# A change to a kernel

A Trainium2 kernel in Tile. Each change is traced through the code before it is run; then its result is given, and at the end why.

## The inputs

From the reference program:

~~~python
D_MODEL = 1024
BATCH = 1
SEQ = 1024
DEPTH = 1
CHUNK = 64
Q_BLOCK = 128
GMLP_BLOCK = 128
A_GROUPS = 4
A_GDIM = 64
A_WIDTH = A_GROUPS * A_GDIM
B_HEADS = 4
B_QK_DIM = 64
B_V_DIM = 2 * B_QK_DIM
B_WIDTH = B_HEADS * B_V_DIM
C_HEADS = 4
C_HEAD_DIM = 64
C_WIDTH = C_HEADS * C_HEAD_DIM
IDX_HEADS = 8
IDX_DIM = 32
TOPK_MAX = 256
MIX_WIDTH = A_WIDTH + B_WIDTH + C_WIDTH
FFN_HIDDEN = -(-8 * D_MODEL // (3 * 256)) * 256
OFF_A_U = 0
OFF_A_V = OFF_A_U + A_WIDTH
OFF_B_Q = OFF_A_V + A_WIDTH
OFF_B_K = OFF_B_Q + B_HEADS * 2 * B_QK_DIM
OFF_B_V = OFF_B_K + B_HEADS * 2 * B_QK_DIM
OFF_C_Q = OFF_B_V + B_WIDTH
OFF_C_K = OFF_C_Q + C_WIDTH
OFF_C_V = OFF_C_K + C_WIDTH
OFF_I_Q = OFF_C_V + C_WIDTH
OFF_I_K = OFF_I_Q + IDX_HEADS * IDX_DIM
OFF_I_W = OFF_I_K + IDX_DIM
IN_WIDTH = OFF_I_W + IDX_HEADS
DEEPNORM_ALPHA = (2 * DEPTH) ** 0.25
DEEPNORM_BETA = (8 * DEPTH) ** -0.25
LN_EPS = 1e-5
kernel_name = 'hybrid_gmlp_diffattn_dsa_deepnorm'
_drawn_inputs = setup_inputs
def setup_inputs(seed: int = 0) -> dict:
    key = jax.random.key(seed)
    ks = jax.random.split(key, 20)
    f32 = jnp.float32
    nrm = lambda k, shape: jax.random.normal(k, shape, dtype=f32)
    return {
        'x': nrm(ks[0], (BATCH, SEQ, D_MODEL)),
        'w_in': nrm(ks[1], (DEPTH, D_MODEL, IN_WIDTH)) * D_MODEL ** -0.5,
        'gmlp_w_s': nrm(ks[2], (DEPTH, A_GROUPS, GMLP_BLOCK, GMLP_BLOCK)) * GMLP_BLOCK ** -0.5,
        'gmlp_b_s': 1.0 + 0.1 * nrm(ks[3], (DEPTH, A_GROUPS, GMLP_BLOCK)),
        'gmlp_ln_g': 1.0 + 0.05 * nrm(ks[4], (DEPTH, A_GROUPS, A_GDIM)),
        'gmlp_ln_b': 0.02 * nrm(ks[5], (DEPTH, A_GROUPS, A_GDIM)),
        'lam_q1': 0.1 * nrm(ks[6], (DEPTH, B_QK_DIM)),
        'lam_k1': 0.1 * nrm(ks[7], (DEPTH, B_QK_DIM)),
        'lam_q2': 0.1 * nrm(ks[8], (DEPTH, B_QK_DIM)),
        'lam_k2': 0.1 * nrm(ks[9], (DEPTH, B_QK_DIM)),
        'diff_subln_g': 1.0 + 0.05 * nrm(ks[10], (DEPTH, B_V_DIM)),
        'w_out': nrm(ks[11], (DEPTH, MIX_WIDTH, D_MODEL)) * MIX_WIDTH ** -0.5 * DEEPNORM_BETA,
        'ln1_g': 1.0 + 0.05 * nrm(ks[12], (DEPTH, D_MODEL)),
        'ln1_b': 0.02 * nrm(ks[13], (DEPTH, D_MODEL)),
        'w_gu': nrm(ks[14], (DEPTH, D_MODEL, 2 * FFN_HIDDEN)) * D_MODEL ** -0.5,
        'w_down': nrm(ks[15], (DEPTH, FFN_HIDDEN, D_MODEL)) * FFN_HIDDEN ** -0.5 * DEEPNORM_BETA,
        'ln2_g': 1.0 + 0.05 * nrm(ks[16], (DEPTH, D_MODEL)),
        'ln2_b': 0.02 * nrm(ks[17], (DEPTH, D_MODEL)),
    }
def setup_inputs(seed=0):
    import zlib
    import numpy as np
    out = dict(_drawn_inputs(seed))
    spreads = {}
    factors = {'gmlp_b_s': 3.781,
     'gmlp_ln_g': 8.0,
     'gmlp_ln_b': 37.243,
     'lam_q1': 200.0,
     'lam_k1': 2.678,
     'lam_k2': 200.0,
     'diff_subln_g': 3.55,
     'ln2_b': 2.881}
    for name, (base, spread) in spreads.items():
        noise = np.random.default_rng([zlib.crc32(name.encode()), seed]).standard_normal(out[name].shape)
        drawn = base * np.exp(spread * noise) if base else spread * noise
        out[name] = jnp.asarray(drawn.astype(out[name].dtype))
    for name, factor in factors.items():
        out[name] = (out[name] * factor).astype(out[name].dtype)
    return out
~~~

## The kernel

This version passes the check below. Parts that the changes do not touch are left out, as marked.

~~~python
import math
from contextlib import ExitStack
import concourse.bass as bass
import concourse.tile as tile
from concourse import mybir
from concourse.masks import make_identity
from concourse._compat import with_exitstack
F32 = mybir.dt.float32
F32R = mybir.dt.float32r
BF16 = mybir.dt.bfloat16
I32 = mybir.dt.int32
U16 = mybir.dt.uint16
AF = mybir.ActivationFunctionType
OP = mybir.AluOpType
AX = mybir.AxisListType
P = 128
S = 1024
DM = 1024
NT = S // P
KC = DM // P
FF = 2816
NF = FF // P
G = 2
B_Q, B_K, B_V = 512, 1024, 1536
C_Q, C_K, C_V = 2048, 2304, 2560
I_Q, I_K, I_W = 2816, 3072, 3104
IN_W = 3112
NH = 4
SLOPES = [2.0 ** (-2.0 * (h + 1)) for h in range(NH)]
TOPK = 256
ALPHA = 2.0 ** 0.25
LAM_INIT = 0.8 - 0.6 * math.exp(0.0)
EPS = 1e-5
BIG = 3.0e38
GC = math.sqrt(2.0 / math.pi)
ACT_BLOCKS = [5, 6, 7]
NPLAIN = 2
LASTN = 6
FILL_ORDER = ["v0", "b0", "b1", "b2", "v2", "b3", "vc", "c0", "g", "c1"]
INDEX_FILLS = [(11, 1), (6, 1), (13, 1), (8, 1), (2, 1), (8, 1)]
FIRST_FILL = 1
GMLP_ORDER = ["uv", "u", "u", "u", "v", "v", "vs", "vs", "s", "s"]
UNITS = [
# ... lines 44 to 51 left out
FILLS = [
# ... lines 53 to 60 left out
STEPS_A = [
# ... lines 62 to 69 left out
STEPS_D = [
# ... lines 71 to 78 left out
SELECT_AFTER = {25: [2], 30: [3, 4], 34: [6, 5], 40: [7]}
SEL_BLOCKS = [2, 3, 4, 5, 6, 7]
def pieces(n):
    r = []
    o = 0
    while o < n:
        w = min(512, n - o)
        if 0 < n - o - w < 256:
            w = n - o - 256
        r.append((o, max(w, 256)))
        o += w
    return r
# ... lines 91 to 96 left out
):
# ... lines 98 to 101 left out
    wgu = w_gu[0].rearrange("(k p) f -> p k f", p=P)
    wdn = w_down[0]
    pool = ctx.enter_context(tc.tile_pool(name="pool", bufs=1))
    psum = ctx.enter_context(tc.tile_pool(name="psum", bufs=2, space=bass.MemoryType.PSUM))
    dram = ctx.enter_context(tc.tile_pool(name="dram", bufs=1, space=bass.MemoryType.DRAM))
    def tl(tag, bufs, name, shape=(P, 1024), dt=F32):
        b = bufs
        n = math.prod(shape[1:])
        if tag in ("big", "sc", "at", "o") or n % 1024 == 0:
            return pool.tile(list(shape), dt, tag=tag, bufs=b, name=name)
        t = pool.tile([P, 1024], dt, tag=tag, bufs=b, name=name)[0:shape[0], 0:n]
        return t if len(shape) == 2 else t.rearrange("p (a b) -> p a b", a=shape[1])
    def st(name, shape=(P, 1024), dt=F32R):
        return tl("st", 11, name, shape, dt)
    def pp(name, shape=(P, 1024), dt=F32):
        return tl("p", 5, name, shape, dt)
    def vt(name, shape=(P, 4, 256)):
        return tl("v", 3, name, shape)
    def big(name):
        return tl("big", 4, name, (P, KC, 512), F32R)
    def small(name, w=1, dt=F32, bufs=5):
        return pool.tile([P, w], dt, tag=f"s_{name}", bufs=bufs, name=name)
    def ps_mm(name):
        return psum.tile([P, 512], F32, tag="mm", bufs=2, name=name)
    def ps_tr(name):
        return psum.tile([P, 512], F32, tag="tr", bufs=2, name=name)
    def ps_qk(name):
        return psum.tile([P, 512], F32, tag="qk", bufs=3, name=name)
    def ps_av(name):
        return psum.tile([P, 512], F32, tag="av", bufs=1, name=name)
    def f(ap):
        return ap.bitcast(F32)
    V, A, GP = nc.vector, nc.scalar, nc.gpsimd
    ENG = {"v": V, "g": GP, "a": A}
    def sub(eng, o, a, b):
        eng.tensor_tensor(o, a, b, OP.subtract)
    def rawload(src, name, shape):
        raw = tl("raw", 2, f"raw_{name}", shape)
        nc.sync.dma_start(raw, src)
        return raw
    def wsplit(raw, name, shape, lo_eng, hi=None, lo=None):
        if hi is None:
            hi = tl("hi", 3, f"hi_{name}", shape, F32R)
            lo = tl("lo", 3, f"lo_{name}", shape, F32R)
        if lo_eng is GP:
            GP.tensor_scalar(hi, raw, 1.0, 1.0, op0=OP.mult, op1=OP.mult)
        else:
            A.activation(hi, raw, AF.Copy)
        sub(lo_eng, lo, raw, f(hi))
        return hi, lo
    def wload(src, name, shape, lo_eng, hi=None, lo=None):
        return wsplit(rawload(src, name, shape), name, shape, lo_eng, hi, lo)
    def mm3(ps, lh, ll, rh, rl, first, last):
        nc.tensor.matmul(ps, lh, rh, start=first, stop=False)
        nc.tensor.matmul(ps, lh, rl, start=False, stop=False)
        nc.tensor.matmul(ps, ll, rh, start=False, stop=last)
    def row_bcast(vec, n):
        return bass.AP(tensor=vec.tensor, offset=vec.offset, ap=[[0, P], [1, n]])
    ident = pool.tile([P, P], F32, name="ident")
    make_identity(nc, ident)
    mhalf = pool.tile([P, 8], F32, name="mhalf")
    V.memset(mhalf, -0.5)
    def rsqrt(o, var, eps, w, pre=None):
        t = small(f"rv{w}", w)
        if pre is None:
            V.tensor_scalar(t, var, eps, None, op0=OP.add)
        else:
            V.tensor_scalar(t, var, pre, eps, op0=OP.mult, op1=OP.add)
        GP.tensor_tensor(o, t, mhalf[:, 0:w], OP.pow)
    xTh = [big(f"xTh{i}") for i in range(2)]
    xTl = [big(f"xTl{i}") for i in range(2)]
    def transpose_split(src, th, tl_, col, wide=False, n=KC):
        for q in range(0, n, 4):
            w = min(4, n - q)
            ps = (ps_qk if wide else ps_tr)("pst")
            for j in range(w):
                nc.tensor.transpose(ps[:, j * P:(j + 1) * P], src[:, (q + j) * P:(q + j + 1) * P], ident)
            v = ps[:, 0:w * P].rearrange("p (a b) -> p a b", a=w)
            o = th[:, q:q + w, col:col + P]
            A.activation(o, v, AF.Copy)
            sub(V, tl_[:, q:q + w, col:col + P], v, f(o))
    MK = 72
    xr = []
    rk = tl("raw", 2, "raw_ik", (P, KC, MK))
    for t in range(NT):
# ... lines 187 to 191 left out
        if t == 4:
            riq = [rawload(win[:, :, I_Q:I_Q + P], "iq0", [P, KC, P])]
    def proj_t(wh, wl, m, half, w0=0, w=512):
        ps = ps_mm("psp")
        for k in range(KC):
            mm3(ps[0:m, w0:w0 + w], wh[:, k, 0:m], wl[:, k, 0:m],
                xTh[half][:, k, w0:w0 + w], xTl[half][:, k, w0:w0 + w], k == 0, k == KC - 1)
        return ps
    def load_xt(h):
        for t in range(4 * h, 4 * h + 4):
            transpose_split(xr[t], xTh[h], xTl[h], (t % 4) * P, t % 2 == 0)
    kst = st("kst")
    iwT = pp("iwT", (8, S))
    def proj_ik(half):
        ps = proj_t(ikh, ikl, MK, half)
        sl = slice(half * 512, half * 512 + 512)
        A.activation(kst[0:64, sl], ps[0:64], AF.Copy)
        sub(V, kst[64:128, sl], ps[0:64], f(kst[0:64, sl]))
        V.tensor_scalar(iwT[:, sl], ps[64:72], 0.0625, None, op0=OP.mult)
    def proj_iq(c, half):
        w0, w = ((256, 256), (0, 512))[half]
        ps = proj_t(*iqw[c], P, half, w0, w)
        o = half * 512 + w0 - 256
        A.activation(hq[c][:, o:o + w], ps[:, w0:w0 + w], AF.Copy)
        sub(V, lq[c][:, o:o + w], ps[:, w0:w0 + w], f(hq[c][:, o:o + w]))
    iqw, hq, lq = [], [], []
    def load_iq(c):
        if c == 1:
            riq.append(rawload(win[:, :, I_Q + P:I_Q + 2 * P], "iq1", [P, KC, P]))
        iqw.append(wsplit(riq[c], f"iq{c}", [P, KC, P], V))
        hq.append(st(f"hq{c}", (P, 768)))
        lq.append(st(f"lq{c}", (P, 768)))
# ... lines 224 to 231 left out
    dist = tl("dist", 1, "dist")
    di = pp("di", dt=I32)
    GP.iota(di, pattern=[[-1, S]], base=896, channel_multiplier=1)
# ... lines 235 to 239 left out
    iw = pool.tile([P, NT, 8], F32, name="iw")
# ... lines 241 to 245 left out
    qd = [dram.tile([4, 2, 32, 768], F32, name=f"qd{c}") for c in range(2)]
# ... lines 247 to 267 left out
        V.tensor_reduce(out=r, in_=ta, axis=AX.X, op=OP.add)
# ... lines 269 to 272 left out
    V.tensor_scalar(neglam, neglam, LAM_INIT, None, op0=OP.subtract)
    subg = pool.tile([P, P], F32, name="subg")
    nc.sync.dma_start(subg, row_bcast(sub_g, P))
    V.tensor_scalar(subg, subg, 1.0 - LAM_INIT, None, op0=OP.mult)
    def proj_n(col, evac):
        ws = [wload(win[:, g * 4:(g + 1) * 4, col:col + 256], f"n{col}_{g}", [P, 4, 256], GP) for g in range(2)]
        yield
        for t in range(0, NT, 2):
            ps = ps_mm("psn")
            for r in range(2):
                sl = slice((t % 4 + r) * P, (t % 4 + r) * P + P)
                o = ps[:, 256 * r:256 * r + 256]
                for k in range(KC):
                    wh, wl = ws[k // 4]
                    mm3(o, xTh[t // 4][:, k, sl], xTl[t // 4][:, k, sl],
                        wh[:, k % 4], wl[:, k % 4], k == 0, k == KC - 1)
            evac(t, ps)
            yield
    def values(col, name, tiles):
        def ev(t, ps):
            v = ps.rearrange("p (a b) -> p a b", a=2)
            for m in range(2):
                if t == 0:
                    tiles.append(vt(f"{name}{m}", (P, NT, P)))
                A.activation(tiles[m][:, t:t + 2], v[:, :, m * P:m * P + P], AF.Copy)
        return proj_n(col, ev)
    mixd = [dram.tile([P, DM], F32, name=f"mixd{i}") for i in range(NT)]
    hd = [dram.tile([P, 2, S], F32, name=f"hd{i}") for i in range(NF // 2)]
    x1d = [dram.tile([P, DM], F32, name=f"x1d{i}") for i in range(NT)]
    sc_all = tl("sc", 1, "sc_all", (P, 4224))
    SC = {}
    o = 0
# ... lines 305 to 344 left out
        def gelu2(ps, dst=None):
            tt = st("g1", (P, 2, 512), F32)
            t0, t1 = tt[:, 0], tt[:, 1]
            A.activation(t0, ps, AF.Copy)
            A.activation(t1, t0, AF.Square, scale=math.sqrt(0.044715 * GC))
            V.scalar_tensor_tensor(t1, t1, GC, t0, op0=OP.add, op1=OP.mult)
            A.activation(t1, t1, AF.Tanh)
            V.scalar_tensor_tensor(t1 if dst is None else dst, t1, 1.0, t0, op0=OP.add, op1=OP.mult)
            return t0, t1
# ... lines 354 to 356 left out
        def q8(ap):
            return ap.rearrange("p (g c) -> p g c", g=8)
# ... lines 359 to 374 left out
        def spatial():
            t, t1 = held.pop(0)
            sg = ps_tr("sg")
            t3, s3 = t1.rearrange("p (r c) -> p r c", r=2), sg.rearrange("p (r c) -> p r c", r=2)
            for g in range(4):
                c = slice(64 * g, 64 * g + 64)
                nc.tensor.matmul(s3[:, :, c], env['wst'][:, g], t3[:, :, c], start=True, stop=True)
            b4 = env['bs'][:, None, :, None].to_broadcast([P, 2, 4, 64])
            V.tensor_tensor(t1.rearrange("p (r g c) -> p r g c", r=2, g=4), sg.rearrange("p (r g c) -> p r g c", r=2, g=4), b4, OP.add)
            V.scalar_tensor_tensor(t1, t1, 0.5, us[t // 4][:, (t // 2) % 2], op0=OP.mult, op1=OP.mult)
            for r in range(2):
                nc.sync.dma_start(mixd[t + r][:, 0:256], t1[:, 256 * r:256 * r + 256])
        def ev_u(t, ps):
            gelu2(ps, us[t // 4][:, (t // 2) % 2])
        def both():
            gv, gu = proj_n(256, ev_v), proj_n(0, ev_u)
            next(gu)
            yield
            prep()
            for step in GMLP_ORDER:
                for o in step:
                    if o == "s":
                        spatial()
                    else:
                        next(gv if o == "v" else gu)
                yield
        return both()
    ACT_B = ACT_BLOCKS
    DVE_B = [i for i in SEL_BLOCKS if i not in ACT_B]
    nbl = {"a": len(ACT_B), "d": len(DVE_B)}
    NB = nbl["a"]
    keys = {}
    for e in "da":
        keys[e] = pool.tile([P, nbl[e]], I32, name=f"key_{e}")
        V.memset(keys[e], 0)
    lim = pool.tile([P, NB], F32, name="lim")
    for j, i in enumerate(ACT_B):
        V.memset(lim[:, j:j + 1], 2.0 * (TOPK - 0.25) - P * (i + 1))
    junk2 = pool.tile([P, 2, S], BF16, name="junk2")
    junk, junk_a = junk2[:, 0], junk2[:, 1]
    zero = pool.tile([P, len(SEL_BLOCKS)], I32, name="zero")
    V.memset(zero, 0)
    flips, half = {}, {}
    def as_float(dst, k, e):
        t = small(f"bt_{e}", nbl[e], I32, 2)
        V.tensor_scalar(t, k, 31, 0x7FFFFFFF, op0=OP.arith_shift_right, op1=OP.bitwise_and)
        V.scalar_tensor_tensor(dst, k, -1, t, op0=OP.bitwise_xor, op1=OP.bitwise_xor)
    def upper_halves():
        free, t = 0, None
        for i in sorted(DVE_B, key=lambda i: (i == 2, -i)):
            n = P * (i + 1)
            if free < n:
                t, free = st(f"half{i}", (P, 2048), BF16), 2048
            half[i] = t[:, 2048 - free:2048 - free + n]
            free -= n
            V.tensor_copy(half[i], SC[i].bitcast(BF16)[:, 1::2])
    def count_half(th, cnt, dt):
        for j, i in enumerate(DVE_B):
            V.tensor_scalar(junk[:, 0:P * (i + 1)], half[i].bitcast(dt), th[:, j:j + 1], None,
                            op0=OP.is_ge, op1=OP.add, accum_out=cnt[:, j:j + 1])
    low = {}
# ... lines 436 to 439 left out
        sg = small("sgn", nb, F32, 1)
        V.tensor_copy(sg, key)
        V.tensor_scalar(sg, sg, 0.0, None, op0=OP.is_ge)
        off = small("off", nb, F32, 1)
        V.tensor_scalar(off, sg, 65535.0, None, op0=OP.mult)
# ... lines 445 to 457 left out
    def bisect_low(b):
        nb, lk = nbl["d"], low["key"]
        cand = small("cand", nb, F32, 2)
        cnt = small("cnt_d", nb, F32, 2)
        V.tensor_scalar(cand, lk, float(1 << b), None, op0=OP.add)
        count_half(cand, cnt, U16)
        V.tensor_tensor(cnt, cnt, low["need"], OP.is_ge)
        V.scalar_tensor_tensor(lk, cnt, float(1 << b), lk, op0=OP.mult, op1=OP.add)
        if b == 0:
            li = small("lowi", nb, I32, 1)
            V.tensor_copy(li, lk)
            V.tensor_tensor(keys["d"], keys["d"], li, OP.bitwise_or)
    def bisect(b, e):
# ... lines 471 to 492 left out
        V.scalar_tensor_tensor(key, fl, b, key, op0=OP.logical_shift_left, op1=OP.bitwise_or)
        if b == 31:
            m = pool.tile([P, nbl[e]], I32, name=f"flip_{e}")
# ... lines 496 to 500 left out
        lo = small("nlo", NB, I32, 1)
        hi = small("nhi", NB, I32, 1)
        ca = small("nca", NB, I32, 1)
        V.tensor_scalar(lo, key, 0xFFFF, None, op0=OP.bitwise_and)
        V.tensor_scalar(lo, lo, 1, None, op0=OP.add)
        V.tensor_scalar(hi, key, 16, 0xFFFF, op0=OP.logical_shift_right, op1=OP.bitwise_and)
        V.tensor_scalar(ca, lo, 16, None, op0=OP.logical_shift_right)
        V.tensor_tensor(hi, hi, ca, OP.add)
        V.tensor_scalar(lo, lo, 0xFFFF, None, op0=OP.bitwise_and)
        nxt = small("nxt", NB, I32, 1)
        V.scalar_tensor_tensor(nxt, hi, 16, lo, op0=OP.logical_shift_left, op1=OP.bitwise_or)
# ... lines 512 to 522 left out
    def select(i):
# ... lines 524 to 526 left out
        if e not in thrs:
            thrs[e] = pool.tile([P, nbl[e]], I32, name=f"thr_{e}")
            as_float(thrs[e], keys[e], e)
        n = P * (i + 1)
        th = f(thrs[e])[:, j:j + 1]
# ... lines 532 to 534 left out
        V.tensor_scalar(eq, SC[i], th, None, op0=OP.is_gt, op1=OP.add, accum_out=nj)
        V.tensor_scalar(nj, nj, -1.0, float(TOPK), op0=OP.mult, op1=OP.add)
        V.tensor_scalar(eq, SC[i], th, None, op0=OP.is_equal)
        V.tensor_tensor_scan(cum, eq, eq, 0.0, OP.add, OP.bypass)
        V.scalar_tensor_tensor(eq, cum, nj, eq, op0=OP.is_gt, op1=OP.mult)
        V.scalar_tensor_tensor(eq, SC[i], th, eq, op0=OP.is_lt, op1=OP.add)
        V.scalar_tensor_tensor(SC[i], eq, -BIG, dist[:, S - n:S], op0=OP.mult, op1=OP.min)
    def q_stacks(col, scales, name, res):
        wh, wl = wload(win[:, :, col:col + P], name, [P, KC, P], GP)
        yield
# ... lines 545 to 547 left out
        for half in range(2):
# ... lines 549 to 552 left out
            V.scalar_tensor_tensor(q0[64:128, sl], ps[0:64], scales[0], f(q0[0:64, sl]), op0=OP.mult, op1=OP.subtract)
            V.scalar_tensor_tensor(q1[0:64, sl], ps[64:128], scales[1], f(q1[64:128, sl]), op0=OP.mult, op1=OP.subtract)
            yield
    def k_stacks(col, name, rh, rl):
        wh, wl = wload(win[:, :, col:col + P], name, [P, KC, P], GP)
        yield
        kh = [st(f"{name}_h{m}") for m in range(2)]
        kl = st(f"{name}_l")
        rh += kh
        rl += [kl[0:64], kl[64:128]]
        for half in range(2):
            ps = proj_t(wh, wl, P, half)
            sl = slice(half * 512, half * 512 + 512)
            for m in range(2):
                a = slice(64 * m, 64 * m + 64)
                b = slice(64 - 64 * m, 128 - 64 * m)
                A.activation(kh[m][a, sl], ps[a], AF.Copy)
                sub(V, kl[a, sl], ps[a], f(kh[m][a, sl]))
                nc.sync.dma_start(f(kh[m][b, sl]), f(kh[m][a, sl]))
            yield
    def prob_tiles(i, c):
        if c * (i + 1) <= KC:
            t = pp("pt")
            return [t[:, j * P * (i + 1):(j + 1) * P * (i + 1)] for j in range(c)]
        return [pp("pt") for _ in range(c)]
    def softmax(i, m, q, kh, kl, bias, slope, p):
# ... lines 579 to 581 left out
        for o, w in pieces(n):
            ps = ps_qk("psq")
            nc.tensor.matmul(ps[:, 0:w], q[:, i * P:(i + 1) * P], kh[:, o:o + w], start=True, stop=False)
            nc.tensor.matmul(ps[:, 0:w], q[64 * m:64 * m + 64, i * P:(i + 1) * P], kl[:, o:o + w], start=False, stop=True)
            w = min(w, n - o)
            prev = BIG if nm is None else nm
            nm = small(f"nm{o}")
            V.tensor_tensor_reduce(out=p[:, o:o + w], in0=ps[:, 0:w], in1=bias[:, o:o + w], scale=-slope, scalar=prev,
                                   op0=OP.add, op1=OP.min, accum_out=nm)
        A.activation(p[:, 0:n], p[:, 0:n], AF.Exp, bias=nm, scale=-1.0, accum_out=sm)
        return p, sm
    def prio(n):
        return tc.high_priority(n)
    def attend(i, a, vsl, ps):
        nk = i + 1
        for j0 in range(0, nk, 4):
            jn = min(4, nk - j0)
            pt = ps_tr("psa")
            for j in range(jn):
                nc.tensor.transpose(pt[:, j * P:(j + 1) * P], a[:, (j0 + j) * P:(j0 + j + 1) * P], ident)
            at = tl("at", 3, "at", (P, 512))
            A.activation(at[:, 0:jn * P], pt[:, 0:jn * P], AF.Copy)
            for j in range(jn):
                nc.tensor.matmul(ps, at[:, j * P:(j + 1) * P], vsl(j0 + j), start=(j0 + j == 0), stop=(j0 + j == nk - 1))
    def diff_unit(h, i, qs, kh, kl, vb):
        n = P * (i + 1)
        bias = dist[:, S - n:S]
        p1, p2 = prob_tiles(i, 2)
        _, s1 = softmax(i, 0, qs[0], kh[0], kl[0], bias, SLOPES[h], p1)
        _, s2 = softmax(i, 1, qs[1], kh[1], kl[1], bias, SLOPES[h], p2)
# ... lines 612 to 618 left out
        ps = ps_av("pso")
# ... lines 620 to 624 left out
        rsqrt(rs, ss, EPS, 1, pre=1.0 / P)
# ... lines 626 to 628 left out
    bits = {e: list(range(31, -1, -1)) for e in "ad"}
    def bisect_steps(e, n):
        for _ in range(min(n, len(bits[e]))):
            bisect(bits[e].pop(0), e)
            if e == "a" and not bits[e]:
                settle()
    def run(gen, n=100):
        for _ in range(n):
            if next(gen, 0) == 0:
                break
    def stream(gens):
        gens = list(gens)
        for j, g in enumerate(gens):
            if j == 0:
                run(g, 1)
            k = 0
            for _ in g:
                k += 1
                if k == 1 and j + 1 < len(gens):
                    run(gens[j + 1], 1)
                yield
    def heads(qcol, kcol, scales, name):
        r = ([], [], [])
        return r, [q_stacks(qcol, scales, f"{name}q", r[0]), k_stacks(kcol, f"{name}k", r[1], r[2])]
# ... lines 653 to 659 left out
    def flag(name, g):
        for k, _ in enumerate(g):
            made[name] = k
            yield
# ... lines 664 to 668 left out
    def ensure(qk, v, u):
        while min(made.get(qk + "q", 0), made.get(qk + "k", 0)) < 1 + u // 4 or made.get(v, 0) < 1 + u // 2:
            next(fill)
# ... lines 672 to 677 left out
    def scale_rows(o, r, e):
        if e == "a":
            A.activation(o, o, AF.Copy, scale=r)
        else:
            ENG[e].tensor_scalar(o, o, r, 1.0, op0=OP.mult, op1=OP.mult)
    def copy(o, src, e):
        if e == "a":
            A.activation(o, src, AF.Copy)
        else:
            ENG[e].tensor_copy(o, src)
    def dsa_pair(c, i):
        n = P * (i + 1)
        bias = SC[i] if i in SC else dist[:, S - n:S]
        q, kh, kl = hc[c]
        ps = ps_av("psc")[:, 0:P]
# ... lines 693 to 698 left out
        for j0 in range(0, nk, 4):
            jn = min(4, nk - j0)
            at = []
            for m in range(2):
                pt = ps_tr("psa")
                for j in range(jn):
                    nc.tensor.transpose(pt[:, j * P:(j + 1) * P], pr[m][:, (j0 + j) * P:(j0 + j + 1) * P], ident)
                at.append(tl("at", 3, "at", (P, 512)))
                copy(at[m][:, 0:jn * P], pt[:, 0:jn * P], "av"[m])
            for j in range(jn):
                for m in range(2):
                    hs = slice(64 * m, 64 * m + 64)
                    nc.tensor.matmul(ps[hs], vc[c][:, j0 + j, hs], at[m][:, j * P:(j + 1) * P],
                                     start=(j0 + j == 0), stop=(j0 + j == nk - 1))
        oc = tl("o", 4, "oc", (P, P))
        copy(oc, ps, "a")
        nc.sync.dma_start(mixd[i][:, 768 + c * P:768 + (c + 1) * P], oc)
    def layer_norm(z, gt, bt, eps, mode, parts=1):
        stt = small("lst", 12, bufs=2)
        mv = small("lmv", 2, bufs=2)
        for q in range(2):
            V.bn_stats(stt[:, 6 * q:6 * q + 6], z[:, 512 * q:512 * q + 512])
        V.bn_aggr(mv, stt)
        rs = small("lrs", 1, bufs=2)
        rsqrt(rs, mv[:, 1:2], eps, 1)
        yield
        w = DM // parts
        cols = [slice(q * w, q * w + w) for q in range(parts)]
        if mode == "mix":
            nb = small("lnb", 1, bufs=2)
            a, b = cols
            V.scalar_tensor_tensor(z[:, a], z[:, a], mv[:, 0:1], gt[:, a], op0=OP.subtract, op1=OP.mult)
            V.scalar_tensor_tensor(nb, mv[:, 0:1], -1.0, rs, op0=OP.mult, op1=OP.mult)
            A.activation(z[:, b], z[:, b], AF.Identity, bias=nb, scale=rs)
            V.scalar_tensor_tensor(z[:, a], z[:, a], rs, bt[:, a], op0=OP.mult, op1=OP.add)
            yield a
            GP.tensor_tensor(z[:, b], z[:, b], gt[:, b], OP.mult)
            GP.tensor_tensor(z[:, b], z[:, b], bt[:, b], OP.add)
            yield b
            return
        for sl in cols:
            V.scalar_tensor_tensor(z[:, sl], z[:, sl], mv[:, 0:1], gt[:, sl], op0=OP.subtract, op1=OP.mult)
        for sl in cols:
            V.scalar_tensor_tensor(z[:, sl], z[:, sl], rs, bt[:, sl], op0=OP.mult, op1=OP.add)
            yield sl
    def load_gb(g, b, name, alloc):
        gt = alloc(f"{name}g")
        bt = alloc(f"{name}b")
        nc.sync.dma_start(gt, row_bcast(g, DM))
        nc.sync.dma_start(bt, row_bcast(b, DM))
        return gt, bt
    zs, ms = [None] * NT, [None] * NT
    wo = [[], []]
    x1Th, x1Tl = [None] * 2, [None] * 2
    def mix_in(t):
        mx = tl("raw", 2, "mx")
        nc.sync.dma_start(mx, mixd[t])
        nh, nl, shp = f"mTh{t}", f"mTl{t}", (P, KC, P)
        if t in (3, 4):
            ms[t] = pp(nh, shp, F32R), pp(nl, shp, F32R)
        else:
            ms[t] = tl("hi", 3, nh, shp, F32R), tl("lo", 3, nl, shp, F32R)
        transpose_split(mx, *ms[t], 0, n=6)
        v = mx[:, 6 * P:].rearrange("p (a b) -> p a b", a=2)
        A.activation(ms[t][0][:, 6:8], v, AF.Copy)
        sub(GP, ms[t][1][:, 6:8], v, f(ms[t][0][:, 6:8]))
    def z_in(t):
        zs[t] = vt("z0", (P, DM)) if t == 0 else st(f"z{t}", dt=F32) if t < 3 else pp("z3") if t == 3 else zb[:, t - 4]
        A.dma_start(zs[t], x2[t * P:(t + 1) * P, :])
    def out_half(t, d):
        mh, ml = ms[t]
        ps = ps_mm("psz")
        for k in range(KC):
            wh, wl = wo[d][k // 2]
            mm3(ps, mh[:, k], ml[:, k], wh[:, k % 2], wl[:, k % 2], k == 0, k == KC - 1)
        zz = zs[t][:, d * 512:(d + 1) * 512]
        V.scalar_tensor_tensor(zz, zz, ALPHA, ps, op0=OP.mult, op1=OP.add)
    def x8(name, dt=F32R):
        return pool.tile([P, 4, 512], dt, tag="x8", bufs=15, name=name)
    def finish1(t):
        run(layer_norm(zs[t], g1t, b1t, EPS, "dve"))
        nc.sync.dma_start(x1d[t], zs[t])
        if t < 4:
            transpose_split(zs[t], x1Th[0], x1Tl[0], t * P)
            return
        col = slice((t - 4) * P, (t - 3) * P)
        for q in range(2):
            ps = ps_tr("pst")
            for j in range(4):
                nc.tensor.transpose(ps[:, j * P:(j + 1) * P], zs[t][:, (4 * q + j) * P:(4 * q + j + 1) * P], ident)
            v = ps.rearrange("p (a b) -> p a b", a=4)
            A.activation(bh[q][:, :, col], v, AF.Copy)
            sub(V, bl[q][:, :, col], v, f(bh[q][:, :, col]))
            A.activation(br[q][:, :, col], v, AF.Copy)
    selected = set()
    def pick(j):
        if j not in selected:
            selected.add(j)
            select(j)
# ... lines 798 to 839 left out
        sl = slice(2 * g, 2 * g + 2)
# ... lines 841 to 850 left out
    bh, bl, br = ([x8(f"b{e}{q}", F32 if e == "r" else F32R) for q in range(2)] for e in "hlr")
# ... lines 852 to 854 left out
    xh = [x1Th[0][:, 4 * q:4 * q + 4] for q in range(2)]
    xl = [x1Tl[0][:, 4 * q:4 * q + 4] for q in range(2)]
    def combos():
        r = [x8(f"T{k}r", F32) for k in range(4)]
        t1, t2, t3, t4 = r
        sub(V, t1, br[0], f(xh[0]))
        sub(V, t1, t1, f(xl[0]))
        sub(GP, t3, br[1], br[0])
        sub(V, t2, br[1], t1)
        sub(V, t4, f(xh[1]), t2)
        V.tensor_tensor(t4, t4, f(xl[1]), OP.add)
        T = [None] * 4
        for k in (1, 0, 2, 3):
            h, l = T[k] = x8(f"T{k}h"), x8(f"T{k}l")
            A.activation(h, r[k], AF.Copy)
            sub(V, l, r[k], f(h))
        return T
    def w4(name, tag="st", bufs=11):
        return tl(tag, bufs, name, (P, KC, P), F32R)
    def hidden(c):
        return pp(f"th{c}")
    def put(c, th):
        return nc.sync.dma_start(hd[c // 2][:, c % 2], th).ins
    def raws(c):
        r = []
        for n, o in (("g", 0), ("u", FF)):
            r.append(rawload(wgu[:, :, o + c * P:o + (c + 1) * P], f"{n}{c}", (P, KC, P)))
        return r
    def pair(name, r, eng, h, l):
        A.activation(h, r, AF.Copy)
        sub(eng, l, r, f(h))
        return h, l
    def up_plain(c):
        w = [pair(n, r, V, w4(f"{n}h{c}"), w4(f"{n}l{c}")) for n, r in zip("gu", raws(c))]
        th = hidden(c)
        for half in range(2):
            ps = []
            for n, (h, l) in zip("gu", w):
                ps.append(ps_qk(f"p{n}"))
                for k in range(KC):
                    X = (xh[k // 4], xl[k // 4]) if half == 0 else (bh[k // 4], bl[k // 4])
                    mm3(ps[-1], h[:, k], l[:, k], X[0][:, k % 4], X[1][:, k % 4], k == 0, k == KC - 1)
            t = th[:, half * 512:half * 512 + 512]
            A.activation(t, ps[0], AF.Tanh, scale=0.5)
            V.scalar_tensor_tensor(t, t, 1.0, ps[0], op0=OP.add, op1=OP.mult)
            V.tensor_tensor(t, t, ps[1], OP.mult)
        return put(c, th)
    def up_strassen(c):
        g, u = raws(c)
        a, b = pp(f"s12_{c}", (P, KC, P)), pp(f"s34_{c}", (P, KC, P))
        GP.tensor_tensor(a[:, 0:4], u[:, 0:4], u[:, 4:8], OP.add)
        sub(GP, a[:, 4:8], a[:, 0:4], g[:, 0:4])
        sub(GP, b[:, 0:4], g[:, 0:4], u[:, 0:4])
        sub(GP, b[:, 4:8], g[:, 4:8], a[:, 4:8])
        w = {"g": pair("g", g, V, w4(f"gh{c}", "hi", 3), w4(f"gl{c}", "lo", 3))}
        for n, t in (("s12", a), ("s34", b)):
            w[n] = pair(n, t, V, w4(f"{n}h{c}"), w4(f"{n}l{c}"))
        uu = w4(f"uu{c}")
        u = pair("u", u[:, 4:8], V, uu[:, 0:4], uu[:, 4:8])
        def mul(ps, pair, o, X, first, last):
            h, l = pair
            for k in range(4):
                mm3(ps, h[:, o + k], l[:, o + k], X[0][:, k], X[1][:, k], first and k == 0, last and k == 3)
        tmp = vt(f"tp{c}", (P, 1024))
        t0, t1 = tmp[:, 0:512], tmp[:, 512:1024]
        sg = vt(f"sg{c}", (P, 1024))
        s0, s1 = sg[:, 0:512], sg[:, 512:1024]
        th = hidden(c)
        h0, h1 = th[:, 0:512], th[:, 512:1024]
        p1 = ps_mm("p1")
        mul(p1, w["g"], 0, (xh[0], xl[0]), True, True)
        A.activation(t0, p1, AF.Copy)
        p2 = ps_mm("p2")
        mul(p2, w["g"], 4, (xh[1], xl[1]), True, True)
        V.tensor_tensor(h0, p2, t0, OP.add)
        p6 = ps_tr("p6")
        mul(p6, w["s12"], 4, T[1], True, True)
        V.tensor_tensor(t0, p6, t0, OP.add)
        p5 = ps_tr("p5")
        mul(p5, w["s12"], 0, T[0], True, True)
        V.tensor_tensor(t1, p5, t0, OP.add)
        p7 = ps_qk("p7")
        mul(p7, w["s34"], 0, T[2], True, True)
        V.tensor_tensor(h1, p7, t1, OP.add)
        V.tensor_tensor(t0, p7, t0, OP.add)
        A.activation(s0, h0, AF.Tanh, scale=0.5)
        V.scalar_tensor_tensor(h0, s0, 1.0, h0, op0=OP.add, op1=OP.mult)
        p3 = ps_qk("p3")
        mul(p3, w["s34"], 4, (bh[1], bl[1]), True, True)
        V.tensor_tensor(t1, p3, t1, OP.add)
        A.activation(s1, t1, AF.Tanh, scale=0.5)
        V.scalar_tensor_tensor(t1, s1, 1.0, t1, op0=OP.add, op1=OP.mult)
        V.tensor_tensor(h1, h1, t1, OP.mult)
        p4 = ps_qk("p4")
        mul(p4, u, 0, T[3], True, True)
        V.tensor_tensor(t0, p4, t0, OP.add)
        V.tensor_tensor(h0, h0, t0, OP.mult)
        return put(c, th)
    for c in range(NF):
        if c == 1 or NPLAIN == 0 and c == 0:
            T = combos()
        lead = (up_plain if c < NPLAIN else up_strassen)(c)
    def split4(name, src, hs, eng):
        r = pp(f"{name}r")
        h = tl("fh", 11, f"{name}h", (P, 1024), F32R)
        l = st(f"{name}l")
        nc.sync.dma_start(r if len(hs) == 2 else r.rearrange("p (a b) -> p a b", a=2), src)
        A.activation(h, r, AF.Copy)
        sub(eng, l, r, f(h))
        return h, l
    def down_in(hh, c):
        if c % 2 == 0:
            hid[c // 2] = split4(f"hd{hh}_{c}", hd[c // 2][:, :, hh * 512:hh * 512 + 512], (P, 2, 512), V)
        wd[c] = split4(f"wd{hh}_{c}", wdn[c * P:(c + 1) * P, :], (P, DM), V)
    def down_mm(ps, t, d, c, first, last):
        h, l = hid[c // 2]
        o = c % 2 * 512 + t * P
        wh, wl = wd[c]
        mm3(ps, h[:, o:o + P], l[:, o:o + P], wh[:, d * 512:d * 512 + 512], wl[:, d * 512:d * 512 + 512], first, last)
    def store(t, ln):
        for cs in ln:
            nc.sync.dma_start(out[0, t * P:(t + 1) * P, cs], ys[t][:, cs])
    ys, pend = [None] * NT, []
    with tc.issue_after(lead):
        g2t, b2t = load_gb(ln2_g, ln2_b, "ln2", lambda n: tl("raw", 2, n))
    for hh in range(2):
        hid, wd = {}, {}
        acc = [al("psd") for al in (ps_qk, ps_qk, ps_qk, ps_av, ps_mm, ps_mm, ps_tr, ps_tr)]
        for c in range(NF - LASTN):
            down_in(hh, c)
            for j in range(8):
                down_mm(acc[j], j // 2, j % 2, c, c == 0, False)
        for c in range(NF - LASTN, NF):
            down_in(hh, c)
        for t in range(4):
            n = 4 * hh + t
            ys[n] = tl("y", 4, f"y{n}")
            with tc.issue_after(lead):
                nc.sync.dma_start(ys[n], x1d[n])
            for d in range(2):
                ps = acc[2 * t + d]
                for c in range(NF - LASTN, NF):
                    down_mm(ps, t, d, c, False, c == NF - 1)
                ds_ = slice(d * 512, d * 512 + 512)
                V.scalar_tensor_tensor(ys[n][:, ds_], ys[n][:, ds_], 2.0 * ALPHA, ps, op0=OP.mult, op1=OP.add)
            ln = layer_norm(ys[n], g2t, b2t, 4.0 * EPS, "mix" if 4 <= n < 7 else "dve", 2)
            next(ln)
            pend.append((n, ln))
            if len(pend) > 1:
                store(*pend.pop(0))
    for q in pend:
        store(*q)
_INS = ['x', 'w_in', 'gmlp_w_s', 'gmlp_b_s', 'gmlp_ln_g', 'gmlp_ln_b', 'lam_q1', 'lam_k1', 'lam_q2', 'lam_k2',
        'diff_subln_g', 'w_out', 'ln1_g', 'ln1_b', 'w_gu', 'w_down', 'ln2_g', 'ln2_b']
_OUTS = [((1, S, DM), 'float32')]
def kernel(**inputs):
# ... lines 1011 to 1017 left out
    for name in _INS:
        a = _np.ascontiguousarray(inputs[name])
        arrays[f"in_{name}_dram"] = a
        args.append(nc.dram_tensor(f"in_{name}_dram", a.shape, _mybir.dt.from_np(a.dtype), kind="ExternalInput").ap())
    for i, (shape, dtype) in enumerate(_OUTS):
        dt = _mybir.dt.from_np(_np.dtype(dtype))
        args.append(nc.dram_tensor(f"out_{i}_dram", shape, dt, kind="ExternalOutput").ap())
# ... lines 1025 to 1029 left out
~~~

## The check

Each version is built for the chip and then run in the instruction-level simulator with its race detector on. The run must end, and the outputs must be finite and agree with the reference within bounds. A version can fail by a data race, a semaphore race, a deadlock, NaN or inf, wrong values, a read of memory that it has not written, or a refusal by the build. The simulator fills memory that was never written with NaN and refuses most reads of bytes that still belong to an earlier tile. Tile gives a tile its slot at its first write; tiles of one tag take their slots in the order in which the code first writes them, while other ready work may be reordered; a deadlock over slots is found when the kernel is built. The race detector takes semaphore waits and drains, with what follows from them, as order. Queue order serves between TensorE's matmuls and transposes, except in the row-tile case below; on another engine it does not order a compute instruction's write after an earlier compute instruction's read, whatever the distance. It also counts as data races, when nothing orders them, two engines on one PSUM bank and 32-partition quadrant, reads included; two matmuls from different row tiles of one tiling mode into one bank and quadrant; and two Pool instructions in which different Q7 cores both read or both write the same 16 partitions, the cores being counted from each operand's start partition. A wait on an engine's compute instruction covers its earlier compute instructions. Most reads of SBUF or PSUM bytes last written under another tensor's name are refused, padding included.

## Change 1, to the kernel above

~~~diff
--- before.py
+++ after.py
@@ -34,8 +34,6 @@
 BIG = 3.0e38
 GC = math.sqrt(2.0 / math.pi)
 ACT_BLOCKS = [5, 6, 7]
-NPLAIN = 2
-LASTN = 6
 FILL_ORDER = ["v0", "b0", "b1", "b2", "v2", "b3", "vc", "c0", "g", "c1"]
 INDEX_FILLS = [(11, 1), (6, 1), (13, 1), (8, 1), (2, 1), (8, 1)]
 FIRST_FILL = 1
@@ -112,7 +110,7 @@
         t = pool.tile([P, 1024], dt, tag=tag, bufs=b, name=name)[0:shape[0], 0:n]
         return t if len(shape) == 2 else t.rearrange("p (a b) -> p a b", a=shape[1])
     def st(name, shape=(P, 1024), dt=F32R):
-        return tl("st", 11, name, shape, dt)
+        return tl("st", 13, name, shape, dt)
     def pp(name, shape=(P, 1024), dt=F32):
         return tl("p", 5, name, shape, dt)
     def vt(name, shape=(P, 4, 256)):
@@ -297,7 +295,6 @@
                 A.activation(tiles[m][:, t:t + 2], v[:, :, m * P:m * P + P], AF.Copy)
         return proj_n(col, ev)
     mixd = [dram.tile([P, DM], F32, name=f"mixd{i}") for i in range(NT)]
-    hd = [dram.tile([P, 2, S], F32, name=f"hd{i}") for i in range(NF // 2)]
     x1d = [dram.tile([P, DM], F32, name=f"x1d{i}") for i in range(NT)]
     sc_all = tl("sc", 1, "sc_all", (P, 4224))
     SC = {}
@@ -557,9 +554,11 @@
         wh, wl = wload(win[:, :, col:col + P], name, [P, KC, P], GP)
         yield
         kh = [st(f"{name}_h{m}") for m in range(2)]
-        kl = st(f"{name}_l")
+        kl = [st(f"{name}_l{m}") for m in range(2)]
         rh += kh
-        rl += [kl[0:64], kl[64:128]]
+        rl += kl
+        for m in range(2):
+            GP.memset(f(kl[m][64 - 64 * m:128 - 64 * m]), 0.0)
         for half in range(2):
             ps = proj_t(wh, wl, P, half)
             sl = slice(half * 512, half * 512 + 512)
@@ -567,7 +566,7 @@
                 a = slice(64 * m, 64 * m + 64)
                 b = slice(64 - 64 * m, 128 - 64 * m)
                 A.activation(kh[m][a, sl], ps[a], AF.Copy)
-                sub(V, kl[a, sl], ps[a], f(kh[m][a, sl]))
+                sub(V, kl[m][a, sl], ps[a], f(kh[m][a, sl]))
                 nc.sync.dma_start(f(kh[m][b, sl]), f(kh[m][a, sl]))
             yield
     def prob_tiles(i, c):
@@ -582,7 +581,7 @@
         for o, w in pieces(n):
             ps = ps_qk("psq")
             nc.tensor.matmul(ps[:, 0:w], q[:, i * P:(i + 1) * P], kh[:, o:o + w], start=True, stop=False)
-            nc.tensor.matmul(ps[:, 0:w], q[64 * m:64 * m + 64, i * P:(i + 1) * P], kl[:, o:o + w], start=False, stop=True)
+            nc.tensor.matmul(ps[:, 0:w], q[:, i * P:(i + 1) * P], kl[:, o:o + w], start=False, stop=True)
             w = min(w, n - o)
             prev = BIG if nm is None else nm
             nm = small(f"nm{o}")
@@ -590,6 +589,10 @@
                                    op0=OP.add, op1=OP.min, accum_out=nm)
         A.activation(p[:, 0:n], p[:, 0:n], AF.Exp, bias=nm, scale=-1.0, accum_out=sm)
         return p, sm
+    ats = pool.tile([P, 4, 512], F32, name="ats")
+    turn = iter(range(1 << 20))
+    def next_at():
+        return ats[:, next(turn) % 4]
     def prio(n):
         return tc.high_priority(n)
     def attend(i, a, vsl, ps):
@@ -599,7 +602,7 @@
             pt = ps_tr("psa")
             for j in range(jn):
                 nc.tensor.transpose(pt[:, j * P:(j + 1) * P], a[:, (j0 + j) * P:(j0 + j + 1) * P], ident)
-            at = tl("at", 3, "at", (P, 512))
+            at = next_at()
             A.activation(at[:, 0:jn * P], pt[:, 0:jn * P], AF.Copy)
             for j in range(jn):
                 nc.tensor.matmul(ps, at[:, j * P:(j + 1) * P], vsl(j0 + j), start=(j0 + j == 0), stop=(j0 + j == nk - 1))
@@ -703,7 +706,7 @@
                 pt = ps_tr("psa")
                 for j in range(jn):
                     nc.tensor.transpose(pt[:, j * P:(j + 1) * P], pr[m][:, (j0 + j) * P:(j0 + j + 1) * P], ident)
-                at.append(tl("at", 3, "at", (P, 512)))
+                at.append(next_at())
                 copy(at[m][:, 0:jn * P], pt[:, 0:jn * P], "av"[m])
             for j in range(jn):
                 for m in range(2):
@@ -773,23 +776,10 @@
             mm3(ps, mh[:, k], ml[:, k], wh[:, k % 2], wl[:, k % 2], k == 0, k == KC - 1)
         zz = zs[t][:, d * 512:(d + 1) * 512]
         V.scalar_tensor_tensor(zz, zz, ALPHA, ps, op0=OP.mult, op1=OP.add)
-    def x8(name, dt=F32R):
-        return pool.tile([P, 4, 512], dt, tag="x8", bufs=15, name=name)
     def finish1(t):
         run(layer_norm(zs[t], g1t, b1t, EPS, "dve"))
         nc.sync.dma_start(x1d[t], zs[t])
-        if t < 4:
-            transpose_split(zs[t], x1Th[0], x1Tl[0], t * P)
-            return
-        col = slice((t - 4) * P, (t - 3) * P)
-        for q in range(2):
-            ps = ps_tr("pst")
-            for j in range(4):
-                nc.tensor.transpose(ps[:, j * P:(j + 1) * P], zs[t][:, (4 * q + j) * P:(4 * q + j + 1) * P], ident)
-            v = ps.rearrange("p (a b) -> p a b", a=4)
-            A.activation(bh[q][:, :, col], v, AF.Copy)
-            sub(V, bl[q][:, :, col], v, f(bh[q][:, :, col]))
-            A.activation(br[q][:, :, col], v, AF.Copy)
+        transpose_split(zs[t], x1Th[t // 4], x1Tl[t // 4], (t % 4) * P)
     selected = set()
     def pick(j):
         if j not in selected:
@@ -848,160 +838,73 @@
         finish1(t)
     for t in range(4, 8):
         out_half(t, 0)
-    bh, bl, br = ([x8(f"b{e}{q}", F32 if e == "r" else F32R) for q in range(2)] for e in "hlr")
+    x1Th[1], x1Tl[1] = big("x1Th1"), big("x1Tl1")
     for t in range(4, 8):
         out_half(t, 1)
         finish1(t)
-    xh = [x1Th[0][:, 4 * q:4 * q + 4] for q in range(2)]
-    xl = [x1Tl[0][:, 4 * q:4 * q + 4] for q in range(2)]
-    def combos():
-        r = [x8(f"T{k}r", F32) for k in range(4)]
-        t1, t2, t3, t4 = r
-        sub(V, t1, br[0], f(xh[0]))
-        sub(V, t1, t1, f(xl[0]))
-        sub(GP, t3, br[1], br[0])
-        sub(V, t2, br[1], t1)
-        sub(V, t4, f(xh[1]), t2)
-        V.tensor_tensor(t4, t4, f(xl[1]), OP.add)
-        T = [None] * 4
-        for k in (1, 0, 2, 3):
-            h, l = T[k] = x8(f"T{k}h"), x8(f"T{k}l")
-            A.activation(h, r[k], AF.Copy)
-            sub(V, l, r[k], f(h))
-        return T
-    def w4(name, tag="st", bufs=11):
-        return tl(tag, bufs, name, (P, KC, P), F32R)
-    def hidden(c):
-        return pp(f"th{c}")
-    def put(c, th):
-        return nc.sync.dma_start(hd[c // 2][:, c % 2], th).ins
-    def raws(c):
-        r = []
-        for n, o in (("g", 0), ("u", FF)):
-            r.append(rawload(wgu[:, :, o + c * P:o + (c + 1) * P], f"{n}{c}", (P, KC, P)))
-        return r
-    def pair(name, r, eng, h, l):
-        A.activation(h, r, AF.Copy)
-        sub(eng, l, r, f(h))
+    ya = tl("sc", 1, "ya", (P, 4, DM))
+    ys = [ya[:, t] for t in range(4)] + [vt(f"y{t}", (P, DM)) for t in range(4, 7)] + [tl("dist", 1, "y7")]
+    for t in range(NT):
+        nc.sync.dma_start(ys[t], x1d[t])
+    def ffn_up(c):
+        gh, gl = wload(wgu[:, :, c * P:(c + 1) * P], f"wg{c}", [P, KC, P], V)
+        uh, ul = wload(wgu[:, :, FF + c * P:FF + (c + 1) * P], f"wu{c}", [P, KC, P], V)
+        t = pp("silu")
+        h = st("gh")
+        l = st("gl")
+        for half in range(2):
+            hs = slice(half * 512, half * 512 + 512)
+            pg = ps_qk("pg")
+            for k in range(KC):
+                mm3(pg, gh[:, k], gl[:, k], x1Th[half][:, k], x1Tl[half][:, k], k == 0, k == KC - 1)
+            pu = ps_qk("pu")
+            for k in range(KC):
+                mm3(pu, uh[:, k], ul[:, k], x1Th[half][:, k], x1Tl[half][:, k], k == 0, k == KC - 1)
+            th = t[:, hs]
+            A.activation(th, pg, AF.Tanh, scale=0.5)
+            V.scalar_tensor_tensor(th, th, 1.0, pg, op0=OP.add, op1=OP.mult)
+            V.tensor_tensor(th, th, pu, OP.mult)
+            A.activation(h[:, hs], th, AF.Copy)
+            sub(V, l[:, hs], th, f(h[:, hs]))
         return h, l
-    def up_plain(c):
-        w = [pair(n, r, V, w4(f"{n}h{c}"), w4(f"{n}l{c}")) for n, r in zip("gu", raws(c))]
-        th = hidden(c)
-        for half in range(2):
-            ps = []
-            for n, (h, l) in zip("gu", w):
-                ps.append(ps_qk(f"p{n}"))
-                for k in range(KC):
-                    X = (xh[k // 4], xl[k // 4]) if half == 0 else (bh[k // 4], bl[k // 4])
-                    mm3(ps[-1], h[:, k], l[:, k], X[0][:, k % 4], X[1][:, k % 4], k == 0, k == KC - 1)
-            t = th[:, half * 512:half * 512 + 512]
-            A.activation(t, ps[0], AF.Tanh, scale=0.5)
-            V.scalar_tensor_tensor(t, t, 1.0, ps[0], op0=OP.add, op1=OP.mult)
-            V.tensor_tensor(t, t, ps[1], OP.mult)
-        return put(c, th)
-    def up_strassen(c):
-        g, u = raws(c)
-        a, b = pp(f"s12_{c}", (P, KC, P)), pp(f"s34_{c}", (P, KC, P))
-        GP.tensor_tensor(a[:, 0:4], u[:, 0:4], u[:, 4:8], OP.add)
-        sub(GP, a[:, 4:8], a[:, 0:4], g[:, 0:4])
-        sub(GP, b[:, 0:4], g[:, 0:4], u[:, 0:4])
-        sub(GP, b[:, 4:8], g[:, 4:8], a[:, 4:8])
-        w = {"g": pair("g", g, V, w4(f"gh{c}", "hi", 3), w4(f"gl{c}", "lo", 3))}
-        for n, t in (("s12", a), ("s34", b)):
-            w[n] = pair(n, t, V, w4(f"{n}h{c}"), w4(f"{n}l{c}"))
-        uu = w4(f"uu{c}")
-        u = pair("u", u[:, 4:8], V, uu[:, 0:4], uu[:, 4:8])
-        def mul(ps, pair, o, X, first, last):
-            h, l = pair
-            for k in range(4):
-                mm3(ps, h[:, o + k], l[:, o + k], X[0][:, k], X[1][:, k], first and k == 0, last and k == 3)
-        tmp = vt(f"tp{c}", (P, 1024))
-        t0, t1 = tmp[:, 0:512], tmp[:, 512:1024]
-        sg = vt(f"sg{c}", (P, 1024))
-        s0, s1 = sg[:, 0:512], sg[:, 512:1024]
-        th = hidden(c)
-        h0, h1 = th[:, 0:512], th[:, 512:1024]
-        p1 = ps_mm("p1")
-        mul(p1, w["g"], 0, (xh[0], xl[0]), True, True)
-        A.activation(t0, p1, AF.Copy)
-        p2 = ps_mm("p2")
-        mul(p2, w["g"], 4, (xh[1], xl[1]), True, True)
-        V.tensor_tensor(h0, p2, t0, OP.add)
-        p6 = ps_tr("p6")
-        mul(p6, w["s12"], 4, T[1], True, True)
-        V.tensor_tensor(t0, p6, t0, OP.add)
-        p5 = ps_tr("p5")
-        mul(p5, w["s12"], 0, T[0], True, True)
-        V.tensor_tensor(t1, p5, t0, OP.add)
-        p7 = ps_qk("p7")
-        mul(p7, w["s34"], 0, T[2], True, True)
-        V.tensor_tensor(h1, p7, t1, OP.add)
-        V.tensor_tensor(t0, p7, t0, OP.add)
-        A.activation(s0, h0, AF.Tanh, scale=0.5)
-        V.scalar_tensor_tensor(h0, s0, 1.0, h0, op0=OP.add, op1=OP.mult)
-        p3 = ps_qk("p3")
-        mul(p3, w["s34"], 4, (bh[1], bl[1]), True, True)
-        V.tensor_tensor(t1, p3, t1, OP.add)
-        A.activation(s1, t1, AF.Tanh, scale=0.5)
-        V.scalar_tensor_tensor(t1, s1, 1.0, t1, op0=OP.add, op1=OP.mult)
-        V.tensor_tensor(h1, h1, t1, OP.mult)
-        p4 = ps_qk("p4")
-        mul(p4, u, 0, T[3], True, True)
-        V.tensor_tensor(t0, p4, t0, OP.add)
-        V.tensor_tensor(h0, h0, t0, OP.mult)
-        return put(c, th)
-    for c in range(NF):
-        if c == 1 or NPLAIN == 0 and c == 0:
-            T = combos()
-        lead = (up_plain if c < NPLAIN else up_strassen)(c)
-    def split4(name, src, hs, eng):
-        r = pp(f"{name}r")
-        h = tl("fh", 11, f"{name}h", (P, 1024), F32R)
-        l = st(f"{name}l")
-        nc.sync.dma_start(r if len(hs) == 2 else r.rearrange("p (a b) -> p a b", a=2), src)
-        A.activation(h, r, AF.Copy)
-        sub(eng, l, r, f(h))
-        return h, l
-    def down_in(hh, c):
-        if c % 2 == 0:
-            hid[c // 2] = split4(f"hd{hh}_{c}", hd[c // 2][:, :, hh * 512:hh * 512 + 512], (P, 2, 512), V)
-        wd[c] = split4(f"wd{hh}_{c}", wdn[c * P:(c + 1) * P, :], (P, DM), V)
-    def down_mm(ps, t, d, c, first, last):
-        h, l = hid[c // 2]
-        o = c % 2 * 512 + t * P
-        wh, wl = wd[c]
-        mm3(ps, h[:, o:o + P], l[:, o:o + P], wh[:, d * 512:d * 512 + 512], wl[:, d * 512:d * 512 + 512], first, last)
     def store(t, ln):
         for cs in ln:
             nc.sync.dma_start(out[0, t * P:(t + 1) * P, cs], ys[t][:, cs])
-    ys, pend = [None] * NT, []
-    with tc.issue_after(lead):
-        g2t, b2t = load_gb(ln2_g, ln2_b, "ln2", lambda n: tl("raw", 2, n))
-    for hh in range(2):
-        hid, wd = {}, {}
-        acc = [al("psd") for al in (ps_qk, ps_qk, ps_qk, ps_av, ps_mm, ps_mm, ps_tr, ps_tr)]
-        for c in range(NF - LASTN):
-            down_in(hh, c)
-            for j in range(8):
-                down_mm(acc[j], j // 2, j % 2, c, c == 0, False)
-        for c in range(NF - LASTN, NF):
-            down_in(hh, c)
-        for t in range(4):
-            n = 4 * hh + t
-            ys[n] = tl("y", 4, f"y{n}")
-            with tc.issue_after(lead):
-                nc.sync.dma_start(ys[n], x1d[n])
+    pend = []
+    groups = [2] * 9 + [4]
+    c0 = 0
+    for g, gn in enumerate(groups):
+        last = g == len(groups) - 1
+        hs = [ffn_up(c0 + c) for c in range(gn)]
+        if last:
+            g2t, b2t = load_gb(ln2_g, ln2_b, "ln2", pp)
+        ws = []
+        for c in range(gn):
+            src = wdn[(c0 + c) * P:(c0 + c + 1) * P, :]
+            if last:
+                loc = {1: st, 3: pp}.get(c)
+                ws.append(wload(src, f"wd{g}_{c}", [P, DM], V, loc(f"wdh{c}", dt=F32R), loc(f"wdl{c}", dt=F32R)) if loc else wload(src, f"wd{g}_{c}", [P, DM], V))
+            else:
+                ws.append(wload(src, f"wd{g}_{c}", [P, DM], V))
+        c0 += gn
+        for t in range(NT):
+            sl = slice(t * P, t * P + P)
             for d in range(2):
-                ps = acc[2 * t + d]
-                for c in range(NF - LASTN, NF):
-                    down_mm(ps, t, d, c, False, c == NF - 1)
+                ps = (ps_mm if d == 0 else ps_tr)("psd")
                 ds_ = slice(d * 512, d * 512 + 512)
-                V.scalar_tensor_tensor(ys[n][:, ds_], ys[n][:, ds_], 2.0 * ALPHA, ps, op0=OP.mult, op1=OP.add)
-            ln = layer_norm(ys[n], g2t, b2t, 4.0 * EPS, "mix" if 4 <= n < 7 else "dve", 2)
-            next(ln)
-            pend.append((n, ln))
-            if len(pend) > 1:
-                store(*pend.pop(0))
+                for c in range(gn):
+                    mm3(ps, hs[c][0][:, sl], hs[c][1][:, sl], ws[c][0][:, ds_], ws[c][1][:, ds_], c == 0, c == gn - 1)
+                if g == 0:
+                    V.scalar_tensor_tensor(ys[t][:, ds_], ys[t][:, ds_], 2.0 * ALPHA, ps, op0=OP.mult, op1=OP.add)
+                else:
+                    V.tensor_tensor(ys[t][:, ds_], ys[t][:, ds_], ps, OP.add)
+            if last:
+                mode = "mix" if 4 <= t < 7 else "dve"
+                ln = layer_norm(ys[t], g2t, b2t, 4.0 * EPS, mode, 2)
+                next(ln)
+                pend.append((t, ln))
+                if len(pend) > 1:
+                    store(*pend.pop(0))
     for q in pend:
         store(*q)
 _INS = ['x', 'w_in', 'gmlp_w_s', 'gmlp_b_s', 'gmlp_ln_g', 'gmlp_ln_b', 'lam_q1', 'lam_k1', 'lam_q2', 'lam_k2',
~~~

### Trace

**Step 1, hunks in order.**
- `NPLAIN` and `LASTN` are dropped.
- `st` goes from 11 to 13 slots of 4 KiB.
- The DRAM tiles `hd` are dropped.
- `k_stacks`: one `kl` becomes two `st` tiles, each half zeroed by a Pool memset; the `sub` target becomes `kl[m]`.
- `softmax`: the second matmul contracts over 128 rows instead of 64.
- `ats`, `[P,4,512]` F32 (8 KiB), with `next_at`, replaces tag `at` (3 × 2 KiB) in `attend` and `dsa_pair`.
- `x8` is dropped; `finish1` uses `transpose_split` for every t.
- `x1Th[1]` and `x1Tl[1]` come from `big`.
- The Strassen FFN, the spill through `hd`, and tags `fh`, `y`, `x8` go. `ys` now lies in `sc`, `v` and `dist`; `ffn_up` and grouped accumulation come in.

**Step 2, removed names.** The printed remaining lines use none of `NPLAIN`, `LASTN`, `hd`, `x8`, `combos`, `lead` or `split4`. `NF` survives only as a constant. The groups are `[2] * 9 + [4]`, a sum of 22 = 2816/128, so `c0` runs 0, 2, …, 16, 18 and the last group covers 18–21. Lines 798–839 and 841–850 are partly unseen, so their names cannot be checked.

**Step 3, does the wider softmax matmul compute the same?** `q0[64:128, sl]` is scaled `ps[0:64]` minus `f(q0[0:64, sl])`: for m=0 the high part is rows 0–63 and the residue rows 64–127. For m=1, `q1[0:64]` is the residue and 64–127 the high part. `kl[m][a, sl]` holds the K residue on a = 64m..64m+63, and `GP.memset(f(kl[m][64 - 64 * m:128 - 64 * m]), 0.0)` clears 64–127 for m=0 and 0–63 for m=1. The product is thus q_high × k_low plus finite residue × 0, the old value. `rl += kl` still gives a list indexed by m. The call lines in `dsa_pair` are left out, but they receive the same two-entry list.

**Step 4, is every byte of `kl[m]` written before it is read?** The memset covers 1024 columns of one half; the two trips of `half` write columns 0–511 and 512–1023 of the other. Reads such as `kl[:, o:o + w]` stay within 1024 columns: `pieces(128)` gives width 256, and `pieces(1024)` gives (0,512) and (512,512). For a small block, columns past n are other keys of the same tile, already written under that name.

**Step 5, Pool cores on the memset.** An operand starting at 64 is counted from core 0, so a Pool write of the same partitions starting at 0 would use core 4 there. Do other Pool instructions write those partitions? In the printed lines Pool writes, among others, `hi`, `lo`, `raw`-fed splits, `di`, the low `ms` tails (`lo`/`p`) and the `mix` layer norm on `v` tiles. The two memsets of one head cover disjoint halves; a later head's memset meets either the same start partition or the disjoint half. Across tiles such a pair is visible: the `hi` and `lo` splits of the same `k_stacks` write 128 partitions from partition 0, against the memset at 64; these lines do not show what orders them. `q_stacks` is partly left out.

**Step 6, `st` slots in attention.** A q/k set was 2+2+1 = 5 and is now 2+2+2 = 6. Two sets take 12 of 13, leaving one for `g1`; before, 10 of 11 left one. The index-phase tiles are partly in left-out lines, but one set there takes one slot more and `st` has two more. Headroom is not reduced.

**Step 7, `ats`.** Trips use parts 0, 1, 2, 3, 0. The fifth copy overwrites part 0 while earlier matmuls may read it. Is that ordered? It is one tile with overlapping bytes, and Tile tracks WAR through access history, so a semaphore wait is generated. The matmuls read columns 0 to jn·128, exactly what the copy wrote. In `dsa_pair` ACT fills one part and Vector another, in disjoint bytes.

**Step 8, space.** `st` grows by 8 KiB and `ats` costs 2 KiB more than `at`. Adding tag caps does not decide: in the old code the two x1 tiles (32), twelve of the fifteen `x8` (96), `st` 44, `p` 20, `hi`/`lo` 24, `raw` 8 and `v` 12 already come to 236 KiB, above the 208 usable on trn2, yet it built. The caps are therefore not held together, and the peak cannot be formed from printed lines. For the new FFN the caps are big 64 + st 52 + p 20 + hi/lo 24 + raw 8 + v 12 + ya 16 (slot 16.5) + dist 4, about 201 KiB. The attention phase is tighter and remains the open risk.

**Step 9, `finish1` and `ys`.** t=4 writes `x1Th[1]` columns 0–127, t=7 columns 384–511; all eight k blocks are covered by q=0 and 4. The `big` slots come from earlier `big` tiles, whose readers are earlier. `ya` needs 16,384 of 16,896 bytes; later `sc`, `v` and `dist` holders wait only on earlier work. The DMA from `x1d[t]` follows the DMA into it, and Tile tracks that dependency.

**Step 10, `ffn_up`.** First trip: two `hi`, two `lo`, one `p`, two `st`. `th` becomes (tanh(g/2)+1)·g·u, twice the wanted hidden value; `2.0 * ALPHA` at g == 0 and `4.0 * EPS` match that factor. `pg` and `pu` occupy two of three `qk` banks; each Vector instruction has at most one PSUM input. Both halves of `h` and `l` are written before the down matmuls.

**Step 11, FFN slots.** A middle group holds four `st` and, after its up work, two `hi` and two `lo`; the next `wg` takes the third and `wu` waits for down matmuls issued earlier, which need nothing later. The last group holds 8 `st` for `hs` plus 2 for `wdh1`/`wdl1`, 10 of 13. `p` holds `g2t`, `b2t`, `wdh3` and `wdl3`, 4 of 5. Chunks 0 and 2 hold two `hi` and two `lo`. No cycle appears.

**Step 12, down accumulation.** Each `psd` starts at c == 0 and stops at c == gn − 1, one group per bank, d=0 on `mm` and d=1 on `tr`. The first group scales `ys` once and nine groups add. In the last, `layer_norm` follows both halves of `ys[t]`; `store(t)` runs at the next trip, and the final `pend` entry at the end.

**Step 13, forecast.** No certain fault was found. The riskiest new access is the full-height read of `kl[m]`, closed by the memset of the opposite half. The main remaining doubt is attention-phase space, as a refusal or a slot deadlock, which the printed lines do not settle. The forecast is a pass.

Verdict before the run: it passes the check (chance of passing: 75 in 100).

### Result

The version passed the check. It also gave the right result on a Trainium2 chip.

## Why change 1 passed

A near version was refused by the build:

~~~text
AssertionError: memset: ap has dtype dt.float32r, which MEMSET cannot write (the compiler back end fails NEFF generation with NCC_IXCG864, an ISA check); memset a float32 bitcast of the access pattern instead, ap.bitcast(dt.float32), which fills it with the constant's float32 bits (a float32r matmul truncates the low 12 mantissa bits of whatever the tile holds)
  line 636, in run: if next(gen, 0) == 0:
  line 644, in stream: for _ in g:
  line 660, in flag: for k, _ in enumerate(g):
  line 561, in k_stacks: GP.memset(kl[m][64 - 64 * m:128 - 64 * m], 0.0)
~~~

From that version to this one:

~~~diff
--- before.py
+++ after.py
@@ -559,5 +559,5 @@
         rl += kl
         for m in range(2):
-            GP.memset(kl[m][64 - 64 * m:128 - 64 * m], 0.0)
+            GP.memset(f(kl[m][64 - 64 * m:128 - 64 * m]), 0.0)
         for half in range(2):
             ps = proj_t(wh, wl, P, half)
@@ -590,4 +590,8 @@
         A.activation(p[:, 0:n], p[:, 0:n], AF.Exp, bias=nm, scale=-1.0, accum_out=sm)
         return p, sm
+    ats = pool.tile([P, 4, 512], F32, name="ats")
+    turn = iter(range(1 << 20))
+    def next_at():
+        return ats[:, next(turn) % 4]
     def prio(n):
         return tc.high_priority(n)
@@ -599,5 +603,5 @@
             for j in range(jn):
                 nc.tensor.transpose(pt[:, j * P:(j + 1) * P], a[:, (j0 + j) * P:(j0 + j + 1) * P], ident)
-            at = tl("at", 3, "at", (P, 512))
+            at = next_at()
             A.activation(at[:, 0:jn * P], pt[:, 0:jn * P], AF.Copy)
             for j in range(jn):
@@ -703,5 +707,5 @@
                 for j in range(jn):
                     nc.tensor.transpose(pt[:, j * P:(j + 1) * P], pr[m][:, (j0 + j) * P:(j0 + j + 1) * P], ident)
-                at.append(tl("at", 3, "at", (P, 512)))
+                at.append(next_at())
                 copy(at[m][:, 0:jn * P], pt[:, 0:jn * P], "av"[m])
             for j in range(jn):
~~~

The place most easily broken is the new zero fill in `k_stacks`. `kl[m]` comes from `st`, whose default dtype is `F32R`. The second softmax matmul now reads all 128 rows (`q[:, i * P:(i + 1) * P]`), so half of each `kl[m]` needs zeros under that tile's name. `GP.memset(f(kl[m][64 - 64 * m:128 - 64 * m]), 0.0)` writes them through `f`, a bitcast to float32.

The near version wrote `GP.memset(kl[m][64 - 64 * m:128 - 64 * m], 0.0)`, and the build named that line: MEMSET cannot write a dt.float32r access pattern. The deciding rule comes from the message. That run stopped there, so its other differing lines, the `ats` ones, were not the named cause; `ats` failing or passing without the bitcast is not run.

The filled values are right: m=0 clears rows 64–127, m=1 rows 0–63, and `sub(V, kl[m][a, sl], ...)` writes the other half in two trips of 512 columns. The message's warning about truncated low mantissa bits does no harm, since zero has none set. The residue rows of q therefore meet zeros, and the product equals the old 64-row one.

The trace in hindsight. The forecast was right. Steps 3 and 4 decided it: rows and columns of `kl[m]` are complete and the zeros leave the product unchanged. Step 3 quotes the memset with `f(...)`, but neither step tests its dtype, the one point on which the near version was refused. No step's conclusion is false, but step 5's list of Pool writes is incomplete: it leaves out `GP.tensor_tensor(o, t, mhalf[:, 0:w], OP.pow)` in `rsqrt`, which in `layer_norm` writes a `small` tile and not an `st` one. Step 6 relies on two q tiles per head, which left-out lines of `q_stacks` allocate; step 5 also leaves that function open; step 3 takes the `dsa_pair` call unseen. Step 8 infers overlap of caps from the old kernel having built. The pass settles step 8's doubt about space and a slot deadlock in the build; step 5's Pool conflict did not appear in the simulator run, and the chip gave the right result.

To carry over. When a change adds a memset to a float32r tile, check the dtype of the access pattern written, which must not be float32r (a float32 bitcast serves), and then that fill and data together cover every row that the widened matmul reads.
